# A change to a kernel

A Trainium2 kernel in Tile. Each change is traced through the code before it is run; then its result is given, and at the end why.

## The inputs

From the reference program:

~~~python
D_MODEL = 1024
BATCH = 1
SEQ = 512
DEPTH = 2
CTX_LEN = 256
GRID_W = 64
MIX_WIDTH = D_MODEL
GROUP_W = MIX_WIDTH // 4
HEAD = 64
N_RWKV_HEADS = GROUP_W // HEAD
DECAY_LORA = 64
AAA_LORA = 64
GATE_LORA = 128
LORA_COLS = 2 * DECAY_LORA + 2 * AAA_LORA + GATE_LORA
LORA_SPLITS = (DECAY_LORA, 2 * DECAY_LORA, 2 * DECAY_LORA + AAA_LORA, 2 * DECAY_LORA + 2 * AAA_LORA)
POOL_WINDOWS = (2, 4, 8, 16)
POOL_GROUPS = 4
POOL_CH = GROUP_W // POOL_GROUPS
CHUNK = 128
GMLP_GROUPS = 4
GMLP_CH = GROUP_W // GMLP_GROUPS
FNET_GROUPS = 4
FNET_CH = GROUP_W // FNET_GROUPS
RWKV_COLS = 3 * GROUP_W + LORA_COLS
IN_COLS = RWKV_COLS + GROUP_W + 2 * GROUP_W + GROUP_W
IN_SPLITS = (3 * GROUP_W, RWKV_COLS, RWKV_COLS + GROUP_W, RWKV_COLS + 3 * GROUP_W)
D_FF = -(-8 * D_MODEL // (3 * 256)) * 256
ALPHA = (2 * DEPTH) ** 0.25
BETA = (8 * DEPTH) ** -0.25
LN_EPS = 1e-5
GN_EPS = 64e-5
kernel_name = 'hybrid_rwkv_pool_gmlp_fnet_dit'
~~~

## The kernel

This version passes the check below. Parts that the changes do not touch are left out, as marked.

~~~python
import collections
import heapq
import math
from contextlib import ExitStack, contextmanager
import numpy as np
import concourse.bacc as bacc
import concourse.bass as bass
import concourse.tile as tile
from concourse import mybir
F32 = mybir.dt.float32
F32R = mybir.dt.float32r
AF = mybir.ActivationFunctionType
ALU = mybir.AluOpType
AX = mybir.AxisListType
PSUM = bass.MemoryType.PSUM
# ... lines 16 to 20 left out
DEPTH = 2
# ... lines 22 to 41 left out
def part(f):
    def g(self, *a, **k):
        p = self.nc
        up, p.lab = p.lab, (*p.lab, f.__name__, *(getattr(x, "name", x) for x in a if isinstance(x, (int, Stream))))
        r = f(self, *a, **k)
        p.lab = up
# ... lines 48 to 50 left out
    return math.prod(c for _, c in list(a.ap)[1:])
class Op:
    def __init__(self, i, eng, lab):
        self.i, self.eng, self.lab = i, eng, lab
        self.calls, self.access = [], []
        self.table, self.port, self.cost, self.cols, self.bytes = None, False, 0.0, 0.0, 0
        self.sets = {}
    def call(self, meth, args, kw):
        outs, ins = [], []
# ... lines 60 to 63 left out
        acc = kw.get("start") if self.eng == "tensor" else None
# ... lines 65 to 70 left out
        ps = any(a.space == PSUM for a in outs + ins)
# ... lines 72 to 101 left out
    def matmul(self, n, w, out, transpose):
# ... lines 103 to 119 left out
        s[1].add(place)
        self.cost = sum(t / max(1, len(p)) + (0 if q == 2 else 45) for q, (t, p) in self.sets.items())
        self.cost += SWITCH["tensor"] * (len(self.sets) - 1)
class Program:
    class Engine:
        def __init__(self, prog, name):
            self.prog, self.name = prog, name
        def __getattr__(self, meth):
            return lambda *a, **k: self.prog.add(self.name, meth, a, k)
    def __init__(self, nc):
        self.nc, self.ops, self.lab = nc, [], ()
        self.together = None
        for e in ENGINES:
            setattr(self, e, Program.Engine(self, e))
    def add(self, eng, meth, args, kw):
        if self.together is not None:
            assert eng == "tensor"
            op = self.together
            if not op.calls:
                op.i = len(self.ops)
                self.ops.append(op)
        else:
            op = Op(len(self.ops), eng, self.lab)
            self.ops.append(op)
        op.call(meth, args, kw)
    @contextmanager
    def one(self):
# ... lines 147 to 153 stand in the diff
        b()
        parts = [self.ops[n0:n1], self.ops[n1:]]
        at = []
# ... lines 157 to 163 stand in the diff
            self.ops[q].i = q
class Tiles:
    class Pool:
        def __init__(self, tiles, real, bufs, space):
            self.tiles, self.real, self.bufs, self.space = tiles, real, bufs, space
        def tile(self, shape, dt, tag=None, name="t", bufs=None):
            t = self.tiles
            r = (t.ps if self.space == PSUM else t.sb).tile(shape, dt, name=name)
            t.info[r.name] = (self, shape, dt, tag or name, name, bufs)
            t.tag[r.name] = (id(self), tag or name)
            t.caps[id(self), tag or name] = bufs or self.bufs
            return r
    def __init__(self, ctx, tc):
        self.tc, self.ctx = tc, ctx
        nc = bacc.Bacc("TRN2", target_bir_lowering=False, num_devices=1)
        scratch = tile.TileContext(nc)
        scratch.__enter__()
        self.sb = scratch.alloc_tile_pool(name="v", bufs=1)
        self.ps = scratch.alloc_tile_pool(name="vp", bufs=1, space=PSUM)
        self.info, self.tag, self.caps, self.real = {}, {}, {}, {}
    def pool(self, name, bufs, **kw):
        return Tiles.Pool(self, self.ctx.enter_context(self.tc.tile_pool(name=name, bufs=bufs, **kw)), bufs, kw.get("space"))
    def ap(self, a):
# ... lines 187 to 189 left out
        if r is None:
            p, shape, dt, tag, name, bufs = self.info[a.name]
            r = self.real[a.name] = p.real.tile(shape, dt, tag=tag, name=name, **({"bufs": bufs} if bufs else {}))
        b = bass.AP(r.tensor, a.offset, a.ap)
        return b.bitcast(a.dtype) if a.dtype != r.dtype else b
def region(a, cache={}):
    (ps, pc), *dims = [tuple(d) for d in a.ap]
# ... lines 197 to 200 left out
        for st, ct in dims:
# ... lines 202 to 209 left out
        o.preds, o.succ, o.tiles = set(), [], []
        new = []
        for w, a, acc in o.access:
# ... lines 213 to 271 left out
def latest(ops, prio):
    n = len(ops)
    free = {e: 0.0 for e in ENGINES}
    wait = [len(o.succ) for o in ops]
    at = [0.0] * n
# ... lines 277 to 311 left out
class Clock:
    WINDOW, ENOUGH = 10240 / 3, 3060
    def __init__(self):
        self.win, self.cols, self.slow = 0, collections.Counter(), {0: True}
    def at(self, t):
        w = int(t / self.WINDOW)
        while self.win < w:
            self.slow[self.win + 1] = self.cols[self.win] < self.ENOUGH
            self.win += 1
        return 2 if self.slow[w] else 1
# ... lines 322 to 327 left out
def schedule(ops, tag, caps, prio, horizon, sticky, cold):
    n = len(ops)
    first, last, remaining = {}, {}, collections.Counter()
# ... lines 331 to 342 left out
    wait = [len(o.preds) for o in ops]
    at = [0.0] * n
# ... lines 345 to 370 left out
    while left:
# ... lines 372 to 431 left out
        while ev and ev[0][0] <= t:
            _, kind, i = heapq.heappop(ev)
# ... lines 434 to 458 left out
def emit(nc, tc, order, tiles):
# ... lines 460 to 463 left out
    for o in order:
        for q, (meth, args, kw) in enumerate(o.calls):
            r = getattr(getattr(nc, o.eng), meth)(*[conv(x) for x in args], **{k: conv(x) for k, x in kw.items()})
            tc.keep_in_program_order(r)
            names[r.ins.name] = o
            for nm in o.tiles if len(o.calls) == 1 else {a.name for _, a, _ in o.access}:
                if nm not in seen and nm in tiles.tag and nm in tiles.real:
                    seen.add(nm)
                    p = prev.get(tiles.tag[nm])
                    if p is not None and p[1] != o.eng and p[0] != r.ins.name:
                        tc.add_manual_dep(r.ins, p[0], info)
                    prev[tiles.tag[nm]] = (r.ins.name, o.eng)
    return names
def arrange(ops, tag, caps):
    analyse(ops)
    nr = {}
    at = latest(ops, range(len(ops)))
    for o in ops:
        q = nr.setdefault(o.lab, len(nr))
        at[o.i] -= LEAD[q] if q < len(LEAD) else 0
    return schedule(ops, tag, caps, at, **RULES)[0]
class Stream:
    def __init__(self, name, n, cond):
        self.name, self.n, self.cond = name, n, cond
        self.nt = n // 128
        self.nch = n // 64
        self.nseg = n // 256
        self.S = None
        self.plain = False
class TT:
    def __init__(self, k, nk, n, dt):
        self.kpp, self.n, self.nk = 512 // n, n, nk
        self.k, self.dt = k, dt
        self.pages = {}
    def __getitem__(self, b):
        p = b // self.kpp
        if p not in self.pages:
            self.pages[p] = self.k.page([128, self.kpp, self.n], self.dt)
        return self.pages[p][:, b % self.kpp, :]
class Kern:
    def __init__(self, tiles, prog, ins, out, npages=62, nhalf=14, nraw=4, nw=6, nbk=2):
        self.nc = prog
        self.I, self.out = ins, out
        pool = tiles.pool
        self.const = pool("const", 1)
        self.pg = pool("pg", npages)
        self.hf = pool("hf", nhalf)
        self.raw = pool("raw", nraw)
        self.wp = pool("wp", nw)
        self.bk = pool("bk", nbk)
        self.sm = pool("sm", 4)
        self.lay = pool("lay", 1)
        self.ps = pool("ps", 8, space=PSUM)
        self.dram = tiles.ctx.enter_context(tiles.tc.tile_pool(name="dram", bufs=1, space=DRAM))
        self.x = Stream("x", 512, 0)
        self.c = Stream("c", 256, 1)
    def psum(self):
        return self.ps.tile([128, 512], F32, tag="ps", name="ps")
    def page(self, shape, dt=F32):
        return self.pg.tile(shape, dt, tag="pg", name="page")
    def half(self, shape=(128, 256), dt=F32):
        return self.hf.tile(list(shape), dt, tag="hf", name="half")
    def tn(self, st):
        return self.page([128, 512]) if st.n == 512 else self.half()
    def tl(self, st, key, b):
        if st.n == 512:
            return self.page([128, 512])
        if key not in st.pair:
            st.pair[key] = self.page([128, 2, 256])
        return st.pair[key][:, b, :]
    def act(self, out, in_, func, bias=0.0, scale=1.0):
        return self.nc.scalar.activation(out=out, in_=in_, func=func, bias=bias, scale=scale)
    def cp(self, out, in_, scale=1.0):
        return self.nc.scalar.activation(out=out, in_=in_, func=AF.Copy, scale=scale)
    def tt(self, out, a, b, op, eng=None):
        return (eng or self.nc.vector).tensor_tensor(out=out, in0=a, in1=b, op=op)
    def ts(self, out, a, s1, s2, op0, op1=None, eng=None):
        if op1 is None:
            return (eng or self.nc.vector).tensor_scalar(out=out, in0=a, scalar1=s1, scalar2=None, op0=op0)
        return (eng or self.nc.vector).tensor_scalar(out=out, in0=a, scalar1=s1, scalar2=s2, op0=op0, op1=op1)
    def stt(self, out, a, s, b, op0, op1):
        return self.nc.vector.scalar_tensor_tensor(out=out, in0=a, scalar=s, in1=b, op0=op0, op1=op1)
    def mm(self, out, lhsT, rhs, start=True, stop=True, **kw):
        return self.nc.tensor.matmul(out, lhsT, rhs, start=start, stop=stop, **kw)
    def mm3(self, out, w, x, start, stop, **kw):
        with self.nc.one():
            self.mm(out, w[0], x[0], start, False, **kw)
            self.mm(out, w[0], x[1], False, False, **kw)
            self.mm(out, w[1], x[0], False, stop, **kw)
# ... lines 553 to 560 left out
    def wsplit(self, r, paged=False, n=512):
        h, l = (self.page([128, 512], F32R) if paged else self.wp.tile([128, 514], F32R, tag="w", name="w")[:, 0:n]
                for _ in range(2))
        self.cp(h, r)
        self.tt(l, r, h.bitcast(F32), ALU.subtract)
        return h, l
    @part
    def setup(self):
        nc = self.nc
        cst = self.const.tile([128, C_N], F32, name="cst")
        nc.sync.dma_start(out=cst, in_=self.I["cst"])
        self.cst = cst
        idn = self.const.tile([128, 130], F32, name="idn")
        nc.sync.dma_start(out=idn, in_=self.I["idn"])
        self.ident, self.sel = idn[:, 0:128], idn[:, 128:130]
        self.b64 = cst[:, C_B64:C_B64 + 128]
        self.m0 = cst[:, C_M0:C_M0 + 64]
        self.e0, self.ea, self.eb = (cst[:, c:c + 32] for c in (C_E0, C_EA, C_EB))
        self.d8 = cst[:, C_D8:C_D8 + 8]
        cc = self.const.tile([128, 16], F32, name="cc")
        nc.sync.dma_start(out=cc, in_=self.I["cc"])
        sg = self.sm.tile([128, 16], F32, tag="sg", name="sg")
        self.act(sg, cc, AF.Sigmoid)
        self.sc32 = self.const.tile([128, NK, 32], F32, name="sc32")
# ... lines 585 to 587 left out
        self.nhalf = self.const.tile([128, 8], F32, name="nhalf")
        nc.gpsimd.memset(self.nhalf, -0.5)
        self.modc, self.bc = [], []
        self.LP, self.pvs = {}, {}
        for l in range(DEPTH):
            self.modc.append(self.const.tile([128, 6, 2, 8], F32, name=f"modc{l}"))
            b = self.const.tile([128, 6, 8], F32, name=f"bc{l}")
            nc.sync.dma_start(out=b, in_=self.I["bc"][l].rearrange("p (v k) -> p v k", v=6))
            for v in (1, 4):
# ... lines 597 to 604 stand in the diff
        r = self.sm.tile([128, 8], F32, tag="rs", name="rs")
        self.ts(v[:, 0:n], var, eps, None, ALU.add)
        self.nc.gpsimd.tensor_tensor(out=r[:, 0:n], in0=v[:, 0:n], in1=self.nhalf[:, 0:n], op=ALU.pow)
        return r
    @part
    def mod(self, l, *vs):
        nc = self.nc
        ps = self.psum()
        for h in range(2):
            c = slice(h * 256, h * 256 + 256)
            for k in range(NK):
                w = self.wload([(lambda r: r, self.I["wm"][l, MODS.index(vs), h, k])])
                with nc.one():
                    for q in range(4):
                        self.mm(ps[32 * q:32 * q + 32, c], self.sc32[:, k, :], w[:, q * 256:(q + 1) * 256],
                                k == 0, k == NK - 1)
        m = self.page([128, 512])
        if 2 in vs:
            b = self.page([128, 512])
            nc.sync.dma_start(out=b, in_=self.I["bmr"][l])
            self.tt(m, ps, b, ALU.add)
# ... lines 626 to 628 left out
        self.cp(m, ps)
        pt = self.psum()
        with nc.one():
            for q in range(4):
                nc.tensor.transpose(pt[:, q * 128:(q + 1) * 128], m[:, q * 128:(q + 1) * 128], self.ident)
        for cond in range(2):
            o = lambda a: a.rearrange("p v (j q) -> p v j q", j=2)
            self.tt(o(self.modc[l][:, vs[0]:vs[0] + 2, cond, :]),
                    pt.rearrange("p (q v j r) -> p r v j q", q=4, v=2, j=2)[:, cond],
                    o(self.bc[l][:, vs[0]:vs[0] + 2, :]), ALU.add)
    @part
    def start(self):
        x, c = self.x, self.c
        for st in (x, c):
            st.hT = (TT(self, NK, st.n, F32R), TT(self, NK, st.n, F32R))
        acc = [self.psum() for _ in range(6)]
# ... lines 645 to 689 left out
    def hT_block(self, st, k, S, B, tiles=None, eng=None):
        tiles = tiles or range(st.nt)
        n = 128 * len(tiles)
        c0 = tiles[0] * 128
        ps = self.psum()[:, 0:n]
# ... lines 695 to 702 left out
        self.act(v, ps, AF.Identity, bias=B[:, k:k + 1], scale=S[:, k:k + 1])
        self.split(v, st.hT[0][k][:, c0:c0 + n], st.hT[1][k][:, c0:c0 + n], eng)
    def make_hT(self, st, S, B, tiles=None):
# ... lines 706 to 722 left out
    def ln_affine(self, st, i, rows, eng=None):
# ... lines 724 to 754 left out
        ps = self.psum()
# ... lines 756 to 782 left out
    def dense_T(self, raw, st, hT, parts=1):
        ps = self.psum()[:, 0:st.n]
# ... lines 785 to 799 left out
    def w_in(self, l, st, blocks, halves=0):
# ... lines 801 to 812 left out
        for st, ps in zip(sts, self.dense_both(raw, sts)):
# ... lines 814 to 861 left out
        for st, pq in zip(sts, pss):
# ... lines 863 to 903 left out
    def pool_mix(self, l, st, blk, ps):
        nc, n = self.nc, st.n
        pv = self.LP[l]["pv"]
        P = nc.gpsimd
        up, lw = slice(64, 128), slice(0, 64)
# ... lines 909 to 937 left out
        ps = self.psum()[:, 0:n]
# ... lines 939 to 942 left out
    def fnet(self, l, st):
# ... lines 944 to 951 left out
        for i in range(st.nt):
# ... lines 953 to 961 left out
            for s in range(2):
                f = slice(s * mc, mc + s * 256)
                for b in range(2):
                    o = slice(b * 256 + s * 128, b * 256 + s * 128 + 128)
                    acc = p[b][:, 0:mc] if s == 0 or not fold else q[:, b]
# ... lines 967 to 984 left out
        st.spilt[k] = d
    def unspill(self, st, k):
        if k in st.spilt:
            t = self.page([128, 512])
# ... lines 989 to 991 left out
    @part
    def rwkv_kk(self, l, st, hp):
        pv = self.LP[l]["pv"]
        k = st.rkv[2 + hp]
        nk = self.tl(st, "nk", hp)
        self.ts(nk, k, pv[:, P_KK + hp:P_KK + hp + 1], -1.0, ALU.mult, ALU.mult)
        s = self.tn(st)
        self.tt(s, nk, nk, ALU.mult, self.nc.gpsimd)
        ps = self.psum()
        heads = self.cst[:, C_B64:C_B64 + 128].rearrange("p (e c) -> p c e", e=2)[:, 0, :]
        tiles = [slice(i * 128, i * 128 + 128) for i in range(st.nt)]
        with self.nc.one():
            for i, t in enumerate(tiles):
                self.mm(ps[:, 2 * i:2 * i + 2], s[:, t], heads)
        q = self.sm.tile([128, 8], F32, tag="kkn", name="kkn")
        q = q[:, 0:2 * st.nt]
        self.act(q, ps[:, 0:2 * st.nt], AF.Sqrt)
        self.ts(q, q, 1e-12, None, ALU.max)
        self.nc.vector.reciprocal(q, q)
        e = self.tn(st)
        self.nc.vector.tensor_copy(e.rearrange("p (q c) -> p q c", c=64), q.unsqueeze(2).to_broadcast([128, 2 * st.nt, 64]))
        ps = self.psum()[:, 0:st.n]
        with self.nc.one():
            for t in tiles:
                self.nc.tensor.transpose(ps[:, t], e[:, t], self.ident)
        self.tt(nk, nk, ps, ALU.mult)
        st.nkk[hp] = nk
    def head_sums(self, st, v):
# ... lines 1020 to 1031 stand in the diff
        r, k, v, nkk = st.rkv.get(hp), st.rkv[2 + hp], st.rkv[4 + hp], st.nkk[hp]
        own = [slice(0, 64), slice(64, 128)]
        c3 = lambda ap: ap.rearrange("p (j t) -> p j t", t=64)
        seg = [i, st.nseg - 1 - i]
        sgs, as_ = [], []
        for d in range(2):
            sl = slice(seg[d] * 256, seg[d] * 256 + 256)
            rev = (lambda a: a) if d == 0 else (lambda a: a[:, ::-1])
            ps = self.psum()
            for z in range(2):
              with nc.one():
                o = slice(hp * 128, hp * 128 + 128)
                self.mm(ps[:, z * 256:z * 256 + 256], lh[:, z, d, o], st.lr[z][d][:, sl], True, False)
                self.mm(ps[:, z * 256:z * 256 + 256], ll[:, z, d, o], st.lr[z][d][:, sl], False, True)
            sgs.append(self.half())
# ... lines 1047 to 1055 stand in the diff
            loc = (lambda a: a[:, sl]) if d == 0 else (lambda a: a[:, sl][:, ::-1])
            rev = (lambda a: a) if d == 0 else (lambda a: a[:, ::-1])
            sg, a = sgs[d], as_[d]
            cs = self.half()
            V.tensor_tensor_scan(cs, self.cst[:, C_SCAN:C_SCAN + 256], sg, 0.0, ALU.mult, ALU.add)
# ... lines 1061 to 1067 stand in the diff
            if st.need_y:
                if (hp, s) not in st.kfb:
                    self.cp(st.kf[hp][:, sl], rev(kd))
                    st.kfb.add((hp, s))
                else:
                    self.tt(st.kf[hp][:, sl], st.kf[hp][:, sl], rev(kd), ALU.add, P)
            nb = self.half()
            self.tt(nb, loc(nkk), a, ALU.mult, P)
            BK = self.bk.tile([128, 4, 3, 64], F32, tag="BK", name="BK")
            self.tt(BK[:, :, 1, :], c3(kd), c3(Pi), ALU.mult)
            self.tt(BK[:, :, 0, :], c3(nb), c3(Pi), ALU.mult)
            self.cp(BK[64:128, :, 2, :], BK[64:128, :, 0, :])
            nl = c3(loc(nkk)) if d == 0 else nkk[:, sl].rearrange("p (j t) -> p j t", t=64)[:, ::-1, ::-1]
            pl = c3(Pt) if d == 0 else c3(Pt)[:, :, ::-1]
            AR.append([self.page([128, 4, 128]) for _ in range(2)])
            KB.append([self.page([128, 4, 128]) for _ in range(2)])
            nq = 128 if st.need_y else 64
            for e in range(2):
                o = own[e]
                A = AR[d][e][o]
                ca, cr = e * 64, 64 - e * 64
                self.tt(A[:, :, ca + 1:ca + 64], nl[o, :, 1:64], c3(Pt)[o, :, 0:63], ALU.mult)
                self.cp(A[:, :, ca:ca + 1], nl[o, :, 0:1])
                if st.need_y:
# ... lines 1092 to 1098 stand in the diff
                for j in range(4):
                    for e in range(2):
                        self.mm(pgs[e][:, j * 128 + qs[e]:j * 128 + qs[e] + nq], bk(e, j),
                                AR[d][e][own[e], j, qs[e]:qs[e] + nq])
            with nc.one():
                for j in range(4):
                    for e in range(2):
                        nc.tensor.transpose(psKs[e][:, j * 64:j * 64 + 64], bk(e, j), self.ident[own[e], own[e]])
            for e in range(2):
                pg, psK = pgs[e], psKs[e]
                o, x = own[e], own[1 - e]
                ca, cr = e * 64, 64 - e * 64
                q0 = qs[e]
                p3 = pg.rearrange("p (j t) -> p j t", j=4)
                mask = self.cst[:, C_MG + (2 * d + e) * 128:C_MG + (2 * d + e) * 128 + 128]
                b3 = lambda r, c, n: mask[r, c:c + n].unsqueeze(1).to_broadcast([64, 4, n])
                self.tt(N[o, 4 * d:4 * d + 4, :], p3[o, :, ca:ca + 64], b3(o, ca, 64), ALU.mult)
                self.tt(AR[d][e][x, :, q0:q0 + nq], p3[x, :, q0:q0 + nq], b3(x, q0, nq), ALU.mult)
# ... lines 1117 to 1261 stand in the diff
                dst = st.y[hp][x, 4 * s:4 * s + 4, :]
                if (hp, s, e) in st.ydone:
                    self.tt(dst, dst, src, ALU.add)
                else:
                    self.cp(dst, src)
                    st.ydone.add((hp, s, e))
    @part
    def readout(self, l, st, hp):
        nc, n = self.nc, st.n
        L = self.LP[l]
        pv, sp = L["pv"], L["sp"]
        own = [slice(0, 64), slice(64, 128)]
        y, nch = st.y[hp], st.nch
        s6 = self.sm.tile([128, 8, 6], F32, tag="s68", name="s68")
        mv = self.sm.tile([128, 8, 2], F32, tag="mv8", name="mv8")
        for c in range(nch):
            nc.vector.bn_stats(out=s6[:, c, :], in_=y[:, c, :])
        for c in range(nch):
            nc.vector.bn_aggr(out=mv[:, c, :], in_=s6[:, c, :])
        r = self.rstd(mv[:, 0:nch, 1], GN_EPS, nch)
        self.tt(y, y, mv[:, 0:nch, 0:1].to_broadcast([128, nch, 64]), ALU.subtract, nc.gpsimd)
        self.tt(y, y, r[:, 0:nch].unsqueeze(2).to_broadcast([128, nch, 64]), ALU.mult, nc.gpsimd)
        ps = [self.psum() for _ in range(nch // 4)]
        z = self.tn(st)
        with nc.one():
          for c in range(nch):
            nc.tensor.transpose(ps[c // 4][own[0], c % 4 * 128:c % 4 * 128 + 128], y[:, c, :], self.ident)
        for b in range(nch // 4):
            for e, o in enumerate(own):
                self.act(z[o, b * 256:b * 256 + 256].rearrange("p (c t) -> p c t", c=4),
                         ps[b][own[0]].rearrange("p (c t) -> p c t", c=4)[:, :, own[1 - e]], AF.Identity,
                         bias=pv[o, P_GB + hp:P_GB + hp + 1], scale=pv[o, P_GG + hp:P_GG + hp + 1])
        kf = st.kf[hp]
        self.stt(kf, kf, pv[:, P_RK + hp:P_RK + hp + 1], st.rkv[hp], ALU.mult, ALU.mult)
        pb = self.head_sums(st, kf)
        t = self.tn(st)
        self.tt(t, pb, st.rkv[4 + hp], ALU.mult)
        self.tt(z, z, t, ALU.add, nc.gpsimd)
        pg = self.psum()[:, 0:n]
        self.mm(pg, sp[:, S_DG + hp * 128:S_DG + hp * 128 + 128], st.sg)
        self.tt(st.mix[hp], pg, z, ALU.mult)
    def residual(self, st, i, h, ps, g, first, eng=None):
        t = self.page([128, 512])
        S = st.S[i][h]
# ... lines 1306 to 1311 left out
    def proj(self, st, hi, lo, ks, w, row, g, first, done=None):
        nk = len(ks)
        acc, ws = {}, {}
        for h in range(2):
            up, self.nc.lab = self.nc.lab, (*self.nc.lab, h)
            if done is None:
                acc = {i: self.psum() for i in range(st.nt)}
# ... lines 1319 to 1361 left out
    def w_out(self, l, st, g, ks, first, done=None):
# ... lines 1363 to 1385 left out
    def ffn(self, l, st, chunks, done):
        g = self.grow(l, st.cond, 2)
        m0 = 0
# ... lines 1389 to 1396 left out
    def load_stream(self, st):
        nc = self.nc
        p = [None, None]
        st.S = [[None, None] for _ in range(st.nt)]
        for h in range(2):
            for i in range(st.nt):
# ... lines 1403 to 1405 left out
                if st.n == 512:
# ... lines 1407 to 1409 left out
                    self.tt(t, t, p[h], ALU.add, nc.vector if i % 2 else nc.gpsimd)
    @part
    def save_stream(self, st):
        st.saved = []
        for i in range(st.nt):
            st.saved.append([])
            for h in range(2):
                d = self.dram.tile([128, 512], F32, tag=f"keepS{i}{h}", name=f"keepS{i}{h}")
                self.nc.sync.dma_start(out=d, in_=st.S[i][h])
                st.saved[i].append(d)
    @part
    def restore_stream(self, st):
        st.S = []
        for i in range(st.nt):
            st.S.append([])
            for h in range(2):
                t = self.page([128, 512])
                self.nc.sync.dma_start(out=t, in_=st.saved[i][h])
                st.S[i].append(t)
    def start_mix(self, l, st, need_y, spilling):
        st.need_y, st.l, st.spilling = need_y, l, spilling
        st.rkv, st.u, st.fz, st.nkk, st.kf, st.groups, st.y = {}, {}, {}, {}, {}, {}, {}
        st.lr = {}
        st.kfb, st.ydone, st.pair, st.spilt = set(), set(), {}, {}
        if st is self.c:
            self.c.W, self.x.W = {}, {}
        if need_y:
            st.mix = TT(self, 8, st.n, F32)
    @part
    def rwkv(self, l, st, hps=(0, 1)):
        x, ctx = self.x, st is self.c
        for hp in hps:
            self.rwkv_kk(l, st, hp)
# ... lines 1443 to 1454 stand in the diff
        def done(i):
            self.ln_norm(st, i)
            if nxt is not None and i % 2:
                self.make_hT(st, S, B, (i - 1, i))
        return done
    def affine(self, st, l, which):
        rows = self.ln_rows(l, which)
        for i in range(st.nt):
            self.ln_affine(st, i, rows)
    def main(self):
        x, c = self.x, self.c
        NR = [9, 10, 11, 12, "v", 15, 16]
        first, last = ((2, 3, 4, 5), True), ((6, 7, 0, 1), False)
        RK = [6, 7, 2, 0, 4, 3, 1, 5, 8]
        both = self.nc.both
# ... lines 1470 to 1480 left out
        def b():
            self.w_in(0, x, [6, 7])
            for b in NR:
                if b == "v":
                    self.w_in_v(0, (c, x))
                else:
                    self.w_in_both(0, b, (c, x))
            self.fnet(0, c)
# ... lines 1489 to 1495 stand in the diff
            self.load_stream(c)
            c.plain = True
            g = self.grow(0, 1, 1)
            self.w_out(0, c, g, *first)
            self.w_out(0, c, g, *last, self.ln(c, 0, 1, (0, 2)))
            self.affine(c, 0, 1)
            self.ffn(0, c, (8, 6, 4, 4), self.ln(c, 0, 2))
            c.plain = False
            self.mod(1, 0, 1)
        both(a, b)
# ... lines 1506 to 1509 left out
            self.w_in(1, c, [6, 7, 2, 4, 3, 5])
            self.rwkv(1, c)
        def b():
            self.load_stream(x)
            g = self.grow(0, 0, 1)
            self.w_out(0, x, g, *first)
# ... lines 1516 to 1522 stand in the diff
        def a():
            self.rwkv(1, x)
        def b():
            self.w_in(1, x, NR)
            self.fnet(1, x)
            self.mod(1, 2, 5)
# ... lines 1529 to 1533 left out
            self.w_out(1, x, x.g, *first)
            x.plain = False
        both(a, b)
        self.w_out(1, x, x.g, *last, self.ln(x, 1, 1, (1, 2)))
        self.affine(x, 1, 1)
        rows = self.ln_rows(1, 2)
        def done(i):
            S = x.S[i]
            mean, r = self.ln_stats(x, i)
            nb = self.sm.tile([128, 1], F32, tag="nb", name="nb")
            self.stt(S[0], S[0], mean, rows[0], ALU.subtract, ALU.mult)
            self.ts(nb, mean, r, -1.0, ALU.mult, ALU.mult)
            self.act(S[1], S[1], AF.Identity, bias=nb, scale=r)
            self.stt(S[0], S[0], r, rows[2], ALU.mult, ALU.add)
            self.tt(S[1], S[1], rows[1], ALU.mult, self.nc.gpsimd)
            self.tt(S[1], S[1], rows[3], ALU.add, self.nc.gpsimd)
# ... lines 1550 to 1552 left out
def constants():
# ... lines 1554 to 1556 left out
    idn = np.concatenate([np.eye(128), p[:, None] % 32 == np.arange(2)[None]], 1).astype(f)
# ... lines 1558 to 1593 left out
    cols = np.arange(64, dtype=f)
# ... lines 1595 to 1600 left out
    return idn, cst, cs, trig, trigc, posemb
def layout(i):
    g = {k: np.asarray(v) for k, v in i.items()}
    idn, cst, cs, trig, trigc, pos = constants()
# ... lines 1605 to 1636 left out
    cols = lambda a: a.reshape(DEPTH, -1, 128).transpose(0, 2, 1)
# ... lines 1638 to 1649 left out
def build(tc, aps, out, plan=None, record=None, **kw):
    with ExitStack() as ctx:
        tiles, prog = Tiles(ctx, tc), Program(tc.nc)
# ... lines 1653 to 1670 left out
~~~

## The check

Each version is built for the chip and then run in the instruction-level simulator with its race detector on. The run must end, and the outputs must be finite and agree with the reference within bounds. A version can fail by a data race, a semaphore race, a deadlock, NaN or inf, wrong values, a read of memory that it has not written, or a refusal by the build. The simulator fills memory that was never written with NaN and refuses most reads of bytes that still belong to an earlier tile. Tile gives a tile its slot at its first write; tiles of one tag take their slots in the order in which the code first writes them, while other ready work may be reordered; a deadlock over slots is found when the kernel is built.

## Change 1, to the kernel above

~~~diff
--- before.py
+++ after.py
@@ -147,7 +147,7 @@
         up, self.together = self.together, self.together or Op(0, "tensor", self.lab)
         yield
         self.together = up
-    def both(self, a, b):
+    def both(self, a, b, rate=1.0):
         n0 = len(self.ops)
         a()
         n1 = len(self.ops)
@@ -157,7 +157,7 @@
         for p, part in enumerate(parts):
             tot, acc = sum(o.cost for o in part), 0.0
             for o in part:
-                at.append((acc / tot, p, o.i, o))
+                at.append((acc / tot * (rate if p else 1.0), p, o.i, o))
                 acc += o.cost
         self.ops[n0:] = [x[3] for x in sorted(at, key=lambda x: x[:3])]
         for q in range(n0, len(self.ops)):
@@ -597,8 +597,8 @@
                 self.ts(b[:, v, :], b[:, v, :], 1.0, None, ALU.add)
             self.bc.append(b)
         self.MR = {}
-        self.NR = self.const.tile([128, 8, 7, 9], F32, name="NR")
-        for q in range(8):
+        self.NR = self.const.tile([128, 16, 7, 9], F32, name="NR")
+        for q in range(16):
             nc.gpsimd.tensor_copy(self.NR[:, q, :, 0], self.d8[:, 1:8])
     def rstd(self, var, eps, n):
         v = self.sm.tile([128, 8], F32, tag="v2", name="v2")
@@ -1020,12 +1020,12 @@
         ps = self.psum()[:, 0:st.n]
         self.mm(ps, self.b64, v)
         return ps
-    def getW(self, st, hp, i):
-        if (hp, i) not in st.W:
-            st.W[hp, i] = [self.page([128, 4, 2, 64]) for _ in range(2)]
-        return st.W[hp, i]
-    @part
-    def group(self, l, st, hp, i):
+    def getW(self, st, i):
+        if i not in st.W:
+            st.W[i] = [[self.page([128, 2, 2, 2, 64]) for _ in range(2)] for _ in range(2)]
+        return st.W[i]
+    @part
+    def group(self, l, st, hp, i, pc):
         nc = self.nc
         pv, om, lh, ll = (self.LP[l][x] for x in ("pv", "om", "lh", "ll"))
         V, P = nc.vector, nc.gpsimd
@@ -1047,9 +1047,8 @@
             as_.append(self.half())
             self.act(sgs[d], rev(ps[:, 0:256]), AF.Sigmoid, bias=pv[:, P_W0 + 2 * d + hp:P_W0 + 2 * d + hp + 1])
             self.act(as_[d], rev(ps[:, 256:512]), AF.Sigmoid, bias=pv[:, P_A0 + 2 * d + hp:P_A0 + 2 * d + hp + 1])
-        AR, KB, W = [], [], self.getW(st, hp, i)
+        AR, KB = [], []
         N = self.page([128, 8, 64])
-        pc = self.sm.tile([128, 2, 4], F32, tag="pc", bufs=6, name="pc")
         for d in range(2):
             s = seg[d]
             sl = slice(s * 256, (s + 1) * 256)
@@ -1061,7 +1060,7 @@
             Pt, Pi = self.half(), self.half()
             self.act(Pt, cs, AF.Exp, scale=-CDEC)
             self.act(Pi, cs, AF.Exp, scale=CDEC)
-            self.cp(pc[:, d, :], Pt[:, 63::64])
+            self.cp(pc[:, hp, d, :], Pt[:, 63::64])
             kd = self.half()
             self.ts(kd, a, pv[:, P_KA + hp:P_KA + hp + 1], om[:, hp:hp + 1], ALU.mult, ALU.add)
             self.tt(kd, kd, loc(k), ALU.mult)
@@ -1092,7 +1091,8 @@
                     rl = c3(r[:, sl]) if d == 0 else c3(r[:, sl])[:, ::-1]
                     self.tt(A[:, :, cr:cr + 64], rl[o], pl[o], ALU.mult, P)
                     P.memset(KB[d][e][own[1 - e], :, cr:cr + 64], 0.0)
-            pgs, psKs = [self.psum() for _ in range(2)], [self.psum()[:, 0:256] for _ in range(2)]
+            pgs, psK = [self.psum() for _ in range(2)], self.psum()
+            psKs = [psK[:, 0:256], psK[:, 256:512]]
             bk = lambda e, j: BK[own[e], j, e:e + 2, :].rearrange("p a b -> p (a b)")
             qs = [0 if st.need_y else e * 64 for e in range(2)]
             with nc.one():
@@ -1117,145 +1117,149 @@
                 if st.need_y:
                     self.tt(KB[d][e][o, :, cr:cr + 64], p3[o, :, cr:cr + 64], b3(o, cr, 64), ALU.mult)
                 self.cp(KB[d][e][:, :, ca:ca + 64], psK.rearrange("p (j c) -> p j c", j=4))
-        T = self.inverse(N)
-        psV = [self.psum(), self.psum()]
-        vr = self.half()
-        self.cp(vr, v[:, seg[1] * 256:(seg[1] + 1) * 256][:, ::-1])
-        for d in range(2):
-            with nc.one():
-              for j in range(4):
-                src = v[:, i * 256 + j * 64:i * 256 + j * 64 + 64] if d == 0 else vr[:, j * 64:j * 64 + 64]
-                nc.tensor.transpose(psV[d][own[0], j * 128:j * 128 + 128], src, self.ident)
-            for e in range(2):
-                self.cp(W[e][own[1 - e], :, d, :], psV[d][own[0]].rearrange("p (j c) -> p j c", j=4)[:, :, e * 64:e * 64 + 64])
-        st.groups[hp, i] = dict(AR=AR, W=W, KB=KB, T=T, pc=pc)
-    @part
-    def inverse(self, N):
+        st.groups[hp, i] = dict(AR=AR, KB=KB, N=N)
+    @part
+    def values(self, st, i):
+        own = [slice(0, 64), slice(64, 128)]
+        W = self.getW(st, i)
+        s = st.nseg - 1 - i
+        for hp in range(2):
+            v = st.rkv[4 + hp]
+            psV = [self.psum(), self.psum()]
+            vr = self.half()
+            self.cp(vr, v[:, s * 256:(s + 1) * 256][:, ::-1])
+            for d in range(2):
+                with self.nc.one():
+                    for j in range(4):
+                        src = v[:, i * 256 + j * 64:i * 256 + j * 64 + 64] if d == 0 else vr[:, j * 64:j * 64 + 64]
+                        self.nc.tensor.transpose(psV[d][own[0], j * 128:j * 128 + 128], src, self.ident)
+                for e in range(2):
+                    for h in range(2):
+                        self.cp(W[e][h][own[1 - e], :, hp, d, :],
+                                psV[d][own[0], h * 256:h * 256 + 256].rearrange("p (j c) -> p j c", j=2)[:, :, e * 64:e * 64 + 64])
+    @part
+    def inverse(self, Ns):
         nc = self.nc
         V, P = nc.vector, nc.gpsimd
         NR = self.NR
-        t = self.page([128, 8, 64])
-        self.tt(t, N, self.m0.unsqueeze(1).to_broadcast([128, 8, 64]), ALU.mult)
-        Nc = self.sm.tile([128, 8, 8], F32, tag="Nc", bufs=2, name="Nc")
-        V.tensor_reduce(out=Nc, in_=t.rearrange("p q (b t) -> p q t b", b=8), axis=AX.X, op=ALU.add)
+        Nc = self.sm.tile([128, 16, 8], F32, tag="Nc", bufs=2, name="Nc")
+        for h in range(2):
+            t = self.page([128, 8, 64])
+            self.tt(t, Ns[h], self.m0.unsqueeze(1).to_broadcast([128, 8, 64]), ALU.mult)
+            V.tensor_reduce(out=Nc[:, 8 * h:8 * h + 8, :], in_=t.rearrange("p q (b t) -> p q t b", b=8), axis=AX.X, op=ALU.add)
         for s in range(7):
             V.stream_shuffle(out=NR[:, :, s:7, s + 1], in_=Nc[:, :, s + 1:8], mask=[i // 8 * 8 + s for i in range(32)])
-        R = self.sm.tile([128, 8, 9], F32, tag="Rc", bufs=2, name="Rc")
-        tm = self.sm.tile([128, 8, 9], F32, tag="Rt", bufs=2, name="Rt")
+        R = self.sm.tile([128, 16, 9], F32, tag="Rc", bufs=2, name="Rc")
+        tm = self.sm.tile([128, 16, 9], F32, tag="Rt", bufs=2, name="Rt")
         V.memset(R[:, :, 0:1], 1.0)
-        V.tensor_copy(R[:, :, 1], self.d8[:, 0:1].to_broadcast([128, 8]))
+        V.tensor_copy(R[:, :, 1], self.d8[:, 0:1].to_broadcast([128, 16]))
         for t_ in range(1, 8):
             self.tt(tm[:, :, 0:t_ + 1], R[:, :, 0:t_ + 1], NR[:, :, t_ - 1, 0:t_ + 1], ALU.mult)
             V.tensor_reduce(out=R[:, :, t_ + 1], in_=tm[:, :, 0:t_ + 1], axis=AX.X, op=ALU.add)
-        q3 = lambda v: v.rearrange("p (q t) -> p q t", q=8)
-        b8 = lambda m: m.unsqueeze(1).to_broadcast([128, 8, 32])
+        q3 = lambda v: v.rearrange("p (q t) -> p q t", q=16)
+        b16 = lambda m: m.unsqueeze(1).to_broadcast([128, 16, 32])
         blk = [slice(32 * g, 32 * g + 32) for g in range(4)]
-        R32 = self.half([128, 8, 32])
-        self.tt(R32.rearrange("p q (b t) -> p q b t", b=4), R[:, :, 1:9].unsqueeze(2).to_broadcast([128, 8, 4, 8]),
-                self.e0.rearrange("p (b t) -> p b t", b=4).unsqueeze(1).to_broadcast([128, 8, 4, 8]), ALU.mult)
+        R32 = self.page([128, 16, 32])
+        self.tt(R32.rearrange("p q (b t) -> p q b t", b=4), R[:, :, 1:9].unsqueeze(2).to_broadcast([128, 16, 4, 8]),
+                self.e0.rearrange("p (b t) -> p b t", b=4).unsqueeze(1).to_broadcast([128, 16, 4, 8]), ALU.mult)
         for mask in (self.ea, self.eb):
-            Rb, Tb, Y, R32 = R32, self.half([128, 8, 32]), self.half([128, 8, 32]), self.half([128, 8, 32])
+            Rb, Tb, Y, R32 = R32, self.page([128, 16, 32]), self.page([128, 16, 32]), self.page([128, 16, 32])
             V.transpose(out=Tb, in_=Rb)
-            ps = self.psum()
-            w = [q3(ps[:, 0:256]), q3(ps[:, 256:512])]
+            w = [q3(self.psum()) for _ in range(2)]
             with nc.one():
-              for q in range(8):
-                for g in blk:
-                    self.mm(w[0][g, q], N[g, q, g.start % 64:g.start % 64 + 32], Tb[g, q], tile_position=(g.start, g.start))
-            self.tt(Y, w[0], b8(mask), ALU.mult)
+                for q in range(16):
+                    for g in blk:
+                        self.mm(w[0][g, q], Ns[q // 8][g, q % 8, g.start % 64:g.start % 64 + 32], Tb[g, q],
+                                tile_position=(g.start, g.start))
+            self.tt(Y, w[0], b16(mask), ALU.mult)
             with nc.one():
-              for q in range(8):
-                for g in blk:
-                    self.mm(w[1][g, q], Y[g, q], Rb[g, q], tile_position=(g.start, g.start))
+                for q in range(16):
+                    for g in blk:
+                        self.mm(w[1][g, q], Y[g, q], Rb[g, q], tile_position=(g.start, g.start))
             self.tt(R32, w[1], Rb, ALU.add)
-        X, Y = self.half([128, 8, 32]), self.half([128, 8, 32])
+        X, Y = self.page([128, 16, 32]), self.page([128, 16, 32])
         V.transpose(out=X, in_=R32)
         a, b = (blk[0], blk[2]), (blk[1], blk[3])
-        T = self.page([128, 8, 64])
-        for e in range(2):
-            P.memset(T[b[e], :, 0:32], 0.0)
-            self.cp(T[a[e], :, 0:32], R32[a[e]])
-            self.cp(T[b[e], :, 32:64], R32[b[e]])
-        ps = self.psum()
-        w = [q3(ps[:, 0:256]), q3(ps[:, 256:512])]
+        Ts = [self.page([128, 8, 64]) for _ in range(2)]
+        for h, T in enumerate(Ts):
+            for e in range(2):
+                P.memset(T[b[e], :, 0:32], 0.0)
+                self.cp(T[a[e], :, 0:32], R32[a[e], 8 * h:8 * h + 8])
+                self.cp(T[b[e], :, 32:64], R32[b[e], 8 * h:8 * h + 8])
+        w = [q3(self.psum()) for _ in range(2)]
         with nc.one():
-          for q in range(8):
-            for e in range(2):
-                self.mm(w[0][b[e], q], N[a[e], q, 32:64], X[a[e], q], tile_position=(a[e].start, b[e].start))
+            for q in range(16):
+                for e in range(2):
+                    self.mm(w[0][b[e], q], Ns[q // 8][a[e], q % 8, 32:64], X[a[e], q], tile_position=(a[e].start, b[e].start))
         self.cp(Y[b[0]], w[0][b[0]])
         V.tensor_copy(Y[b[1]], w[0][b[1]])
         with nc.one():
-          for q in range(8):
-            for e in range(2):
-                self.mm(w[1][a[e], q], Y[b[e], q], R32[b[e], q], tile_position=(b[e].start, a[e].start))
-        self.cp(T[a[0], :, 32:64], w[1][a[0]])
-        V.tensor_copy(T[a[1], :, 32:64], w[1][a[1]])
-        return T
-    @part
-    def scan(self, st, hp, i, first, nxt):
+            for q in range(16):
+                for e in range(2):
+                    self.mm(w[1][a[e], q], Y[b[e], q], R32[b[e], q], tile_position=(b[e].start, a[e].start))
+        for h, T in enumerate(Ts):
+            self.cp(T[a[0], :, 32:64], w[1][a[0], 8 * h:8 * h + 8])
+            V.tensor_copy(T[a[1], :, 32:64], w[1][a[1], 8 * h:8 * h + 8])
+        return Ts
+    @part
+    def scan(self, st, i, pc, Ts, first, nxt):
         nc = self.nc
         own = [slice(0, 64), slice(64, 128)]
-        g = st.groups[hp, i]
-        W, KB, T, AR, pc = g["W"], g["KB"], g["T"], g["AR"], g["pc"]
+        hps = range(2)
+        W, AR, KB = self.getW(st, i), [st.groups[hp, i]["AR"] for hp in hps], [st.groups[hp, i]["KB"] for hp in hps]
         ny = st.need_y
         if first:
             for e in range(2):
-                nc.gpsimd.memset(W[e][own[e], 0], 0.0)
-        ps = [self.psum(), self.psum()]
-        y = self.psum() if ny else None
+                nc.gpsimd.memset(W[e][0][own[e], 0], 0.0)
+        ps = [self.psum().rearrange("p (z h d c) -> p z h d c", z=2, h=2, d=2) for _ in range(2)]
+        y = [self.psum() for _ in hps] if ny else None
         kw = dict(skip_group_check=True)
-        both = [(d, e) for d in range(2) for e in range(2)]
+        each = [(hp, d, e) for hp in hps for d in range(2) for e in range(2)]
+        at = lambda V, e, j: V[e][j // 2][:, j % 2]
         for j in range(4):
-            c0, cu = j * 128, (j + 3) % 4 * 128
             last = j == 3 and nxt is None
             with nc.one():
-                for d, e in both:
-                    self.mm(ps[e][own[e], c0 + d * 64:c0 + d * 64 + 64], AR[d][e][:, j, own[e]], W[e][:, j, d, :], d == 0,
-                            False, **kw)
-            rhs = self.sm.tile([128, 128], F32, tag="rhs", name="rhs")
-            self.cp(rhs[own[0]], ps[0][own[0], c0:c0 + 128])
-            nc.vector.tensor_copy(rhs[own[1]], ps[1][own[1], c0:c0 + 128])
+                for hp, d, e in each:
+                    self.mm(ps[e][own[e], 0, hp, d], AR[hp][d][e][:, j, own[e]], at(W, e, j)[:, hp, d], hp == d == 0, False, **kw)
+                for hp, d, e in each if ny else ():
+                    x = own[1 - e]
+                    self.mm(y[hp][x, j * 128 + d * 64:j * 128 + d * 64 + 64], AR[hp][d][e][:, j, x], at(W, e, j)[:, hp, d],
+                            d == 0, False, **kw)
+            rhs = self.sm.tile([128, 2, 2, 64], F32, tag="rhs", bufs=2, name="rhs")
+            self.cp(rhs[own[0]], ps[0][own[0], 0])
+            nc.vector.tensor_copy(rhs[own[1]], ps[1][own[1], 0])
             with nc.one():
-              for d, e in both:
-                o = own[e]
-                self.mm(ps[e][o, cu + d * 64:cu + d * 64 + 64], T[o, 4 * d + j], rhs[o, d * 64:d * 64 + 64],
-                        d == 0, False, **kw)
-              if not last:
-                for e in range(2):
+                for hp, d, e in each:
                     o = own[e]
-                    self.mm(ps[e][o, c0:c0 + 128], self.ident[o, o], W[e][o, j].rearrange("p d c -> p (d c)"), False, False, **kw)
-            if ny:
-                with nc.one():
-                    for d, e in both:
-                        x = own[1 - e]
-                        self.mm(y[x, c0 + d * 64:c0 + d * 64 + 64], AR[d][e][:, j, x], W[e][:, j, d, :], d == 0, False, **kw)
+                    self.mm(ps[e][o, 1, hp, d], Ts[hp][o, 4 * d + j], rhs[o, hp, d], hp == d == 0, False, **kw)
+                for e in range(2) if not last else ():
+                    o = own[e]
+                    self.mm(ps[e][o, 0].rearrange("p h d c -> p (h d c)"), self.ident[o, o],
+                            at(W, e, j)[o].rearrange("p h d c -> p (h d c)"), False, False, **kw)
             for e in range(2):
                 o = own[e]
-                src = ps[e][o, cu:cu + 128].rearrange("p (d c) -> p d c", d=2)
                 if e == 0:
-                    self.cp(W[e][o, j], src, scale=-1.0)
+                    self.cp(at(W, e, j)[o], ps[e][o, 1], scale=-1.0)
                 else:
-                    self.ts(W[e][o, j], src, -1.0, None, ALU.mult)
+                    self.ts(at(W, e, j)[o], ps[e][o, 1], -1.0, None, ALU.mult)
+            if ny or not last:
+                with nc.one():
+                    for hp, d, e in each if not last else ():
+                        self.mm(ps[e][own[e], 0, hp, d], KB[hp][d][e][:, j, own[e]], at(W, e, j)[:, hp, d], False, True, **kw)
+                    for hp, d, e in each if ny else ():
+                        x = own[1 - e]
+                        self.mm(y[hp][x, j * 128 + d * 64:j * 128 + d * 64 + 64], KB[hp][d][e][:, j, x], at(W, e, j)[:, hp, d],
+                                False, True, **kw)
             if not last:
-                with nc.one():
-                    for d, e in both:
-                        self.mm(ps[e][own[e], c0 + d * 64:c0 + d * 64 + 64], KB[d][e][:, j, own[e]], W[e][:, j, d, :],
-                                False, True, **kw)
                 Wn, jn = (W, j + 1) if j < 3 else (nxt, 0)
                 for e in range(2):
                     o = own[e]
-                    self.tt(Wn[e][o, jn], ps[e][o, c0:c0 + 128].rearrange("p (d c) -> p d c", d=2),
-                            pc[o, :, j:j + 1].to_broadcast([64, 2, 64]), ALU.mult)
-            if ny:
-                with nc.one():
-                    for d, e in both:
-                        x = own[1 - e]
-                        self.mm(y[x, c0 + d * 64:c0 + d * 64 + 64], KB[d][e][:, j, x], W[e][:, j, d, :], False, True, **kw)
+                    self.tt(at(Wn, e, jn)[o], ps[e][o, 0], pc[o, :, :, j:j + 1].to_broadcast([64, 2, 2, 64]), ALU.mult)
         if not ny:
             return
-        for e in range(2):
+        for hp, e in [(hp, e) for hp in hps for e in range(2)]:
             x = own[1 - e]
-            p4 = y[x].rearrange("p (j d c) -> p d j c", j=4, d=2)
+            p4 = y[hp][x].rearrange("p (j d c) -> p d j c", j=4, d=2)
             for d in range(2):
                 s = i if d == 0 else st.nseg - 1 - i
                 src = p4[:, 0] if d == 0 else p4[:, 1, ::-1, :]
@@ -1443,12 +1447,16 @@
             if st.need_y:
                 st.kf[hp] = self.tl(st, "kf", hp)
                 st.y[hp] = self.tl(st, "y", hp).rearrange("p (c v) -> p c v", v=64)
-            for i in range(st.nseg):
-                self.group(l, st, hp, i)
-                nxt = self.getW(x, hp, 0) if ctx else (self.getW(x, hp, i + 1) if i + 1 < st.nseg else None)
-                self.scan(st, hp, i, ctx, nxt)
-            if st.need_y:
-                self.readout(l, st, hp)
+        for i in range(st.nseg):
+            pc = self.sm.tile([128, 2, 2, 4], F32, tag="pc", name="pc")
+            for hp in hps:
+                self.group(l, st, hp, i, pc)
+            Ts = self.inverse([st.groups[hp, i]["N"] for hp in hps])
+            self.values(st, i)
+            nxt = self.getW(x, 0) if ctx else (self.getW(x, i + 1) if i + 1 < st.nseg else None)
+            self.scan(st, i, pc, Ts, ctx, nxt)
+        for hp in hps if st.need_y else ():
+            self.readout(l, st, hp)
     def ln(self, st, l, which, nxt=None):
         if nxt is not None:
             S, B = self.mod_cols(nxt[0], st.cond, nxt[1], (self.pvs[l], P_LN + (which - 1) * 16))
@@ -1489,7 +1497,7 @@
             self.fnet(0, x)
             self.mod(0, 2, 5)
             self.mod(0, 3, 4)
-        both(a, b)
+        both(a, b, 0.5)
         def a():
             self.rwkv(0, x)
         def b():
@@ -1516,7 +1524,7 @@
             self.w_out(0, x, g, *last, self.ln(x, 0, 1, (0, 2)))
             self.affine(x, 0, 1)
             self.ffn(0, x, (6, 6, 7, 3), self.ln(x, 0, 2, (1, 1)))
-        both(a, b)
+        both(a, b, 1.6)
         self.save_stream(x)
         self.start_mix(1, x, True, False)
         self.w_in(1, x, RK, 1)
~~~

### Trace

1. Hunks in order.
 - `both` gains `rate`, which scales part b's sort keys.
 - `NR` goes from [128,8,7,9] to [128,16,7,9].
 - `getW` keys on i and gives four pages [128,2,2,2,64] (e, then chunk pair h; axes j%2, hp, d, c).
 - `group` takes `pc`, writes `pc[:, hp, d, :]`, and puts both heads' transposes into one PSUM tile `psK`, halves 0:256 and 256:512.
 - `values` is split out of `group`.
 - `inverse` handles 16 blocks, with pages instead of halves and two PSUM tiles.
 - `scan` handles both hp: `ps[e]` is a full bank laid out (z,h,d,c), and y has one bank per hp.
 - `rwkv` reorders its loops.
 - Two `both` calls get rates 0.5 and 1.6.

2. `both`: keys are `acc / tot * (rate if p else 1.0)`. Within one part `acc` does not decrease and ties go to `o.i`, so each part keeps its own order. With 0.5 all of b falls within the first half of a; with 1.6 b runs on after a. Dependences come from `analyse` on the resulting order. Whether the slots still suffice depends on `schedule`, whose lines are left out.

3. `NR`: `for q in range(16)` writes column 0 of every row. `stream_shuffle` at s=0 writes `NR[:, :, 0:7, 1]` from `Nc[:, :, 1:8]`, both [128,16,7]; at s=3 both are [128,16,4]; at s=6 both are [128,16,1]. Row t_-1 is read over columns 0..t_: at t_=1 columns 0 and 1 of row 0, at t_=4 columns 0..4 of row 3, at t_=7 columns 0..7 of row 6. Column s+1 exists for rows ≥ s, so every element read has been written. `Nc` is filled by h=0 (0:8) and h=1 (8:16). Growth is 2016 B for NR plus 512+576+576 B for Nc, Rc and Rt, `rhs` stays at 2048 B, and `pc` goes from 192 to 256 B. C_N and the raw shapes are not printed, so no total can be formed.

4. `pc`: `group` for hp=0 and 1, d=0 and 1, writes all 16 columns before `scan` reads `pc[o, :, :, j:j+1]`, broadcast to [64,2,2,64]. `ps[e][o, 0]` is [64,2,2,64] with axes h,d,c, which agrees. The tag falls to the pool's 4 slots, with one tile per segment.

5. `psK`: is one bank for both heads safe? The lines are `psKs = [psK[:, 0:256], psK[:, 256:512]]` and, inside one `nc.one()`, `nc.tensor.transpose(psKs[e][:, j * 64:j * 64 + 64], bk(e, j), self.ident[own[e], own[e]])`.
 - `bk(e, j)` is `BK[own[e], j, e:e + 2, :]`, so the input stands on partitions 0-63 for e=0 and 64-127 for e=1. The contraction is over 64 rows: row tile 0 for e=0, row tile 64 for e=1. The output is 128 partitions by 64 columns in both cases.
 - Issue at j=0: e=0 writes columns 0:64 of all four quadrants; e=1 writes 256:320 of the same four. At j=2 the columns are 128:192 and 384:448; at j=3, 192:256 and 448:512. Neighbours always alternate row tiles, in one 2 KiB bank and in the same quadrants.
 - Disjoint columns do not help: the Trainium skill's PSUM page says different row tiles may not access one bank at the same time, that software must order them, and that such writes of one tiling mode into one bank × quadrant raise the collision error at four or more fp32 columns. The width here is 64.

6. Does anything order the two? Both are TensorE instructions with no consumer between them. The eight transposes run in one group, and the copies `self.cp(KB[d][e][:, :, ca:ca + 64], psK...)` come after. Tile gives two TensorE instructions queue order only, and that is not enough for different row tiles of one tiling mode writing one bank and quadrant. The Trainium skill's TensorE page says tiles in distinct row groups run concurrently, starting about 4 ns apart. Completion in program order does not keep their write streams apart in time. The removed line `[self.psum()[:, 0:256] for _ in range(2)]` gave each head its own half-empty bank, so the separation is gone. This stands as an unordered PSUM bank conflict.

7. Are there others of this kind? `pgs[e]` keeps one bank per e. In `inverse`, `w[0][g, q]` uses row tile g and column tile g, so different row tiles write different quadrants. The later products write `w[0][b[e], q]` from a[e] and `w[1][a[e], q]` from b[e], again distinct quadrants per e. In `scan` the T and identity products (K=64) write `ps[e]`, one bank per e; the y products contract over all 128 rows. In `values` the transposes take 128 input partitions. The conflict is confined to `psK`.

8. Rebinding: `pg, psK = pgs[e], psKs[e]` overwrites the name `psK`, but `psKs` was built before it and the next d rebuilds both. No fault in that.

9. Scan flags. At each j, (0,0,e) has `hp == d == 0` true, so start clears the bits of bank `ps[e]` in the quadrants of own[e]; the other three products find clear bits and overwrite. The T products do the same at z=1, which also clears the z=0 bits; the identity product with start False therefore overwrites z=0 with the state. `rhs` had copied z=0 before T could run. The KB products then accumulate. For y, `d == 0` starts at j and KB of the same j accumulates; the next j's start clears only bits, keeping finished columns. At j=3 with `nxt` None, the state work is skipped.

10. W contents. With ctx, `memset(W[e][0][own[e], 0], 0.0)` covers both hp and d. j=1..3 come from `at(Wn, e, jn)`, and x's segment 0 from c's last step through `getW(x, 0)`. `values` fills own[1-e] of every j: h=0 takes PSUM columns 0:256 (j=0,1), h=1 takes 256:512. Every byte is written before the read.

11. PSUM and pages: `scan` holds four banks with y, out of eight. Two groups hold 18 pages of AR, KB and N, plus four or eight of W. Whether 62 pages suffice depends on unprinted lines.

12. Weighing: arithmetic, flags and indexing hold. Space and slot order stay unresolved. The transposes from row tiles 0 and 64 into one bank, over the same quadrants, occur on every schedule in every `group` call, with nothing between them. The forecast is a PSUM bank conflict reported as a data race.

Verdict before the run: it fails with a data race (chance of passing: 14 in 100).

### Result

The version failed with a data race.

~~~text
PsumBankConflict: PSUM bank conflict (core 0): PE WRITE(ps_1285) and the earlier PE WRITE(ps_1285) both use PSUM bank 0, partitions 0-31, and nothing orders them: the earlier instruction is PE instruction #515 and engine PE is only synchronized with PE instructions through #490. PSUM collision: two Tensor Engine matmuls from different row tiles (stationary operands at SBUF partitions 0 and 64, tiling mode 64x128) write the same PSUM bank quadrant (partitions 0-127 and 0-127) without ordering. The PE array runs different row tiles of one tiling mode concurrently; on trn2 this is NRT error 1004 (PSUM_COLLISION) at 4 or more fp32 columns per matmul and silently wrong sums at 1-2 columns.
Prior Instruction I-1286 :  PE Matmult wait:S[DVE_49]>=120 out=[dt.float32@ps_1285_set:[[512, 128], [1, 64]]] in=[dt.float32@idn_115_set:[[130, 64], [1, 64]], dt.float32@BK_1138_set:[[768, 64], [1, 128]]] start_tensor_calc=True stop_tensor_calc=True is_transpose=True tile_size=(64, 128) tile_position=(0, 0) 
Current Instruction I-1287 :  PE Matmult wait:S[Activation_49]>=103 out=[dt.float32@ps_1285_set+256:[[512, 128], [1, 64]]] in=[dt.float32@idn_115_set+8384:[[130, 64], [1, 64]], dt.float32@BK_1138_set+49216:[[768, 64], [1, 128]]] start_tensor_calc=True stop_tensor_calc=True is_transpose=True tile_size=(64, 128) tile_position=(64, 0) 
~~~

## Trying a fix

Step 5 found this: prior I-1286 at tile_position (0, 0) and current I-1287 at (64, 0) are the e=0 and e=1 transposes of j=0, writing `psK`, printed as ps_1285, at offsets 0 and 256. Each head needs its own bank; step 7's survey shows no second place.

~~~diff
--- before.py
+++ after.py
@@ -1092,6 +1092,5 @@
                     self.tt(A[:, :, cr:cr + 64], rl[o], pl[o], ALU.mult, P)
                     P.memset(KB[d][e][own[1 - e], :, cr:cr + 64], 0.0)
-            pgs, psK = [self.psum() for _ in range(2)], self.psum()
-            psKs = [psK[:, 0:256], psK[:, 256:512]]
+            pgs, psKs = [self.psum() for _ in range(2)], [self.psum()[:, 0:256] for _ in range(2)]
             bk = lambda e, j: BK[own[e], j, e:e + 2, :].rearrange("p a b -> p (a b)")
             qs = [0 if st.need_y else e * 64 for e in range(2)]
~~~

Row tile 0 now writes only the e=0 bank and row tile 64 only the e=1 bank, so queue order suffices within each. The `(p (j c))` view still covers 256 columns. Each direction again takes four PSUM tiles, beside up to four held by `scan` and others in part b, from eight slots. The version before also used four here, but the new `scan` takes one more bank; a slot deadlock or a later hidden fault remains possible, though less likely than a pass. Chance of passing: 77 in 100.

The patched version passed the check.

The pass confirms that separate banks remove the conflict and that slots, flags and values hold in the simulator; the patched version was not run on a chip. The patch cures the fault and adds no ordering. It gives up the merged `psK`: three PSUM tiles per direction become four. Another place would be before the `for d` loop, with one bank per head shared by both directions, which no run tested.

## Why change 1 failed

The rule that decides the case stands in the message and in the Trainium skill's PSUM page: different row tiles of one tiling mode may not write one bank × quadrant unordered, whether or not their columns are disjoint. Before the change, `[self.psum()[:, 0:256] for _ in range(2)]` kept the two heads' row tiles in different banks.

A run on a chip would be hit too. The message gives error 1004 on trn2 at four or more fp32 columns per matmul; here there are 64.

The trace in hindsight. Steps 5 and 6 decided it: row tiles 0 and 64, 128 output partitions, one bank, queue order only. The message confirms the row tiles, the bank and the missing order.

Steps 2, 3 and 11 left slots and space to unprinted lines. The failing version had already been built when it reached the simulator, so neither stopped that build. The patched version passes with one more PSUM tile per direction, so the slots suffice there as well. Its pass also bears out the outcome of steps 4, 9 and 10 under this check: the lines of `pc`, `scan` and `values` that they follow are unchanged by the patch.

To carry over. When a change merges PSUM tiles that matmuls or transposes fill from stationary operands at different start partitions, check whether different row tiles of one tiling mode now write the same bank and quadrants; disjoint columns and TensorE queue order do not separate them.
